# A change to a kernel

A Trainium2 kernel in raw Bass. Each change is traced through the code before it is run; then its result is given, and at the end why.

## The inputs

From the reference program:

~~~python
D_MODEL = 1024
BATCH = 1
SEQ = 256
DEPTH = 2
N_MEM = 256
EPS = 1e-6
ATTN_HEADS = 8
ATTN_KV_HEADS = 2
ATTN_REP = ATTN_HEADS // ATTN_KV_HEADS
ATTN_HEAD_DIM = 64
ATTN_WIDTH = ATTN_HEADS * ATTN_HEAD_DIM
ATTN_KV_WIDTH = ATTN_KV_HEADS * ATTN_HEAD_DIM
WINDOW = 128
ATTN_BLOCK = 128
S5_WIDTH = 512
S5_GROUP = 16
S5_GROUPS = S5_WIDTH // S5_GROUP
S5_STATE = 64
S5_DT_MIN = 0.001
S5_DT_MAX = 0.1
SSD_INNER = D_MODEL
SSD_HEAD_DIM = 64
SSD_HEADS = SSD_INNER // SSD_HEAD_DIM
SSD_GROUPS = 2
SSD_STATE = 64
SSD_CONV = 4
SSD_CHUNK = 128
SSD_CONV_DIM = SSD_INNER + 2 * SSD_GROUPS * SSD_STATE
N_BRANCH = 3
IN_COLS = ATTN_WIDTH + 2 * ATTN_KV_WIDTH + S5_WIDTH + SSD_INNER + SSD_CONV_DIM + SSD_HEADS + N_BRANCH * D_MODEL
XA_HEADS = 4
XA_HEAD_DIM = 64
XA_WIDTH = XA_HEADS * XA_HEAD_DIM
PEER_HEADS = 8
PEER_KEY_DIM = 256
PEER_N_KEYS = 128
PEER_N_EXPERTS = PEER_N_KEYS * PEER_N_KEYS
PEER_TOPK = 16
PEER_TOKEN_BLOCK = 128
~~~

The reference program's inputs, by name, type and shape:

~~~text
x: float32 [1, 256, 1024]
mem: float32 [1, 256, 1024]
norm_mix: float32 [2, 1024]
w_in: float32 [2, 1024, 6672]
attn_sinks: float32 [2, 8]
s5_lambda_re: float32 [2, 32, 64]
s5_lambda_im: float32 [2, 32, 64]
s5_log_dt: float32 [2, 32]
s5_b_re: float32 [2, 32, 64, 16]
s5_b_im: float32 [2, 32, 64, 16]
s5_c_re: float32 [2, 32, 16, 64]
s5_c_im: float32 [2, 32, 16, 64]
s5_d: float32 [2, 512]
s5_glu_a: float32 [2, 512, 1024]
s5_glu_b: float32 [2, 512, 1024]
ssd_conv_w: float32 [2, 4, 1280]
ssd_conv_b: float32 [2, 1280]
ssd_dt_bias: float32 [2, 16]
ssd_a_log: float32 [2, 16]
ssd_d: float32 [2, 16]
ssd_norm: float32 [2, 1024]
w_attn_out: float32 [2, 512, 1024]
w_ssd_out: float32 [2, 1024, 1024]
w_o: float32 [2, 1024, 1024]
norm_xattn: float32 [2, 1024]
norm_mem: float32 [2, 1024]
xa_wq: float32 [2, 1024, 256]
xa_wkv: float32 [2, 1024, 512]
xa_wo: float32 [2, 256, 1024]
norm_ffn: float32 [2, 1024]
peer_wq: float32 [2, 1024, 2048]
peer_k1: float32 [2, 128, 128]
peer_k2: float32 [2, 128, 128]
peer_u: float32 [2, 16384, 1024]
peer_v: float32 [2, 16384, 1024]
norm_final: float32 [1024]
~~~

## The kernel

This version passes the check below. Parts that the changes do not touch are left out, as marked.

~~~python
from contextlib import ExitStack
import math
import numpy as np
import concourse.bass as bass
from concourse import mybir
from concourse.alu_op_type import AluOpType as ALU
F32, F32R, U32, I32 = mybir.dt.float32, mybir.dt.float32r, mybir.dt.uint32, mybir.dt.int32
ACT = mybir.ActivationFunctionType
AX = mybir.AxisListType
P = 128
D = 1024
SEQ = 256
TT = SEQ // P
KT = D // P
HALF = 512
EPS = 1e-6
HEADS, KVH, REP, HD = 8, 2, 4, 64
# ... lines 18 to 20 left out
PH, TOPK, NKEYS = 8, 16, 128
EXPERTS = NKEYS * NKEYS
MAGIC = 12582912.0
TWO_PI = 6.283185
FAR = 1e30
UNIT = 1024
RING = 4
U_QKVUX, U_XK, U_XV, U_Z, U_GAB, U_ATTN, U_GC, U_GLU, U_SSD, U_WO, U_XQ, U_XO = (
    0, 20, 22, 24, 32, 48, 52, 60, 68, 76, 84, 86)
UNITS = 88
J_QKVUX, J_XK, J_XV, J_Z, J_GAB, J_ATTN, J_GC, J_GLU, J_SSD, J_WO, J_XQ, J_XO = (
    0, 10, 11, 12, 16, 24, 28, 32, 40, 44, 48, 49)
JOBS = 53
UNITS_OF_JOB = ([2 * n + 2 for n in range(10)] + [22, 24] + [28, 28, 32, 32] + [34 + 2 * n for n in range(8)]
                + [49, 50, 51, 52] + [54, 56, 58, 60] + [61 + n for n in range(8)] + [70, 72, 74, 76]
                + [80, 80, 84, 84] + [86] + [87, 87, 88, 88])
# ... lines 37 to 43 left out
NPAR = _at
# ... lines 45 to 49 left out
NCONST = _at
SLOTS = 8
ROW = 2 * D
class Signal:
    def __init__(self, sem, per, pre=0):
        self.sem, self.per, self.pre = sem, per, pre
    def at(self, layer, k):
        return layer * self.per + (k + self.pre)
def build(nc, depth, x_d, mem_d, units_d, wq_d, par_d, const_d, gffn_d, gfin_d, table_d, memT_d, out_d):
    ctx = ExitStack()
    with ctx:
        def sb(name, shape, dt=F32):
            return ctx.enter_context(nc.sbuf_tensor(name, shape, dt))
        def sig(name, per, pre=0):
            return Signal(ctx.enter_context(nc.semaphore(name)), per, pre)
        const = sb("const", [P, NCONST])
        par = sb("par", [P, NPAR])
# ... lines 67 to 71 left out
        b_hi, b_lo = sb("b_hi", [P, KT, SEQ], F32R), sb("b_lo", [P, KT, SEQ], F32R)
        wdt_hi, wdt_lo = sb("wdt_hi", [P, P], F32R), sb("wdt_lo", [P, P], F32R)
        arena = sb("arena", [P, SLOTS * ROW])
        gates = sb("gates", [P, 16 * SEQ])
        zs = sb("zs", [P, TT, D])
        uT = sb("uT", [P, 4, SEQ])
        gnat = uT[:, :, :].rearrange("p a b -> p (a b)")
        kvx = sb("kvx", [P, 2 * HALF])
        small = sb("small", [P, 800])
        def cst(name):
            return const[:, CCOLS[name][0]:CCOLS[name][1]]
        def pr(name):
            return par[:, COLS[name][0]:COLS[name][1]]
        def cut(t, start, *shape):
            n = int(np.prod(shape))
            v = t[:, start:start + n]
            if len(shape) == 2:
                v = v.rearrange("p (a b) -> p a b", b=shape[1])
            if len(shape) == 3:
                v = v.rearrange("p (a b c) -> p a b c", b=shape[1], c=shape[2])
            return v
        ident, later, upto = cst("ident"), cst("later"), cst("upto")
        sc0, sc1 = cut(gates, 0, HEADS, P), cut(gates, 1024, HEADS, 2 * P)
        pT0 = cut(gates, 3072, HEADS * P)
        pT1 = cut(arena, 8992, TT, HEADS * P)
# ... lines 97 to 103 stand in the diff
        bb = cut(arena, 15136, 3, 256)
        S5N = 4 * SEQ
        rot_r, rot_i, tmp1, tmp2 = (cut(arena, 4896 + i * S5N, 4, SEQ) for i in range(4))
# ... lines 107 to 112 stand in the diff
        xdec, bN, s0 = cut(arena, 8192, D), cut(arena, 9216, P), cut(arena, 9344, HALF)
        cbm, ytmp = cut(arena, 9856, 4, P), cut(arena, 10368, D)
        sgate = cut(arena, 8192, 2, HALF)
        mergedT = cut(arena, 11392, KT, SEQ)
# ... lines 117 to 129 left out
        def tiny(*shape):
            n = int(np.prod(shape))
            _free[0] += n
            assert _free[0] <= 798
            return cut(small, _free[0] - n, *shape)
# ... lines 135 to 141 stand in the diff
        act_dot, act_gelu, act_w = tiny(16), tiny(16), tiny(16)
# ... lines 143 to 145 left out
        e_i = sb("e_i", [P, 16], I32)
# ... lines 147 to 157 left out
        psum = ctx.enter_context(nc.psum_tensor("psum", [P, 8, HALF], F32))
        PJ, M = [psum[:, i, :] for i in range(2)], [psum[:, i, :] for i in range(2, 8)]
        const_in = sig("const_in", 0, 0)
        x_in, mem_in = sig("x_in", 0), sig("mem_in", 0)
        par_in = sig("par_in", 16)
# ... lines 163 to 167 left out
        ms_ready, root_ready = sig("ms_ready", 4, 1), sig("root_ready", 4, 1)
        xn_ready = sig("xn_ready", 8, 2)
        xT_full, hT_ready = sig("xT_full", 16, 4), sig("hT_ready", 16, 4)
        hi_ready, lo_ready, unit_used = sig("hi_ready", UNITS), sig("lo_ready", UNITS), sig("unit_used", UNITS)
        proj_free = [sig("proj_free0", 27), sig("proj_free1", 26)]
        score_full, score_read = sig("score_full", 4), sig("score_read", 1)
        max_ready, exp_ready, p_ready = sig("max_ready", 2), sig("exp_ready", 2), sig("p_ready", 2)
# ... lines 175 to 182 stand in the diff
        bu_full, bu_read, state_ready, y_full = sig("bu_full", 4), sig("bu_read", 4), sig("state_ready", 4), sig("y_full", 4)
        ys5_pre, ys5_gelu, ys5_ready = sig("ys5_pre", 4), sig("ys5_gelu", 1), sig("ys5_ready", 1)
# ... lines 185 to 189 left out
        cb_full, cb_ready = sig("cb_full", 1), sig("cb_ready", 1)
# ... lines 191 to 197 stand in the diff
        hn_ready = sig("hn_ready", 1)
# ... lines 199 to 205 left out
        row_used = sig("row_used", PH * TT * TOPK)
        peer_added = sig("peer_added", PH * TT)
        gather_go = sig("gather_go", 0)
        routed = sig("routed", PH)
# ... lines 210 to 220 stand in the diff
            sp.dma_start(memT_d.rearrange("p (k t) -> p k t", k=KT), memT0).then_inc(memT_out.sem, 16)
            sp.wait_ge(memT_out.sem, 16)
            with sp.Fori(0, depth) as L:
                sp.wait_ge(hT_ready.sem, hT_ready.at(L, 4))
# ... lines 225 to 296 left out
        def _(pe):
# ... lines 298 to 337 left out
            with pe.Fori(0, depth) as L:
# ... lines 339 to 355 left out
                def columns_T(j, n, src):
                    out = job(j)
                    for i in range(2):
                        tile_T(out[:, i * SEQ:(i + 1) * SEQ], unit(n + i), 0, KT, src).then_inc(unit_used.sem, 1)
                def narrow_T(j, n, k0):
                    out, w = job(j), unit(n)
                    for i in range(2):
                        m = tile_T(out[:, i * SEQ:(i + 1) * SEQ], w, i, 4, bT, k0)
                    m.then_inc(unit_used.sem, 1)
# ... lines 365 to 401 left out
                def s5_inputs(c):
                    if c == 0:
                        pe.wait_ge(zT_ready.sem, zT_ready.at(L, 2))
                    else:
                        pe.wait_ge(bu_read.sem, bu_read.at(L, c))
                    for part in range(2):
                        for b in range(4):
                            r = slice(32 * b, 32 * b + 32)
                            m = nc.tensor.matmul(M[b][:, part * SEQ:(part + 1) * SEQ], Zflat[part][r, c * P:(c + 1) * P],
                                                 uT[r, c, :], start=True, stop=True)
                    m.then_inc(bu_full.sem, 1)
                def s5_outputs(c):
                    pe.wait_ge(state_ready.sem, state_ready.at(L, c + 1))
                    if c >= 2:
                        pe.wait_ge(ys5_pre.sem, ys5_pre.at(L, c - 1))
                    for part, (mat, val) in enumerate(((Cr, xr_), (Ci, xi_))):
                        for b in range(4):
                            m = nc.tensor.matmul(M[4 + c % 2][32 * b:32 * b + 32, 0:SEQ], mat[:, 4 * c + b, :],
# ... lines 420 to 432 stand in the diff
                        k = (kt % 4) * SEQ
                        m = product(out[:, tt * SEQ:(tt + 1) * SEQ], both(bT, ALLP, kt, slice(tt * P, (tt + 1) * P)),
# ... lines 435 to 448 stand in the diff
                        t = nc.tensor.transpose(M[2 + G][:, j * P:(j + 1) * P], sc0[:, 4 * G + j, :], ident)
                    t.then_inc(pT_full.sem, 1)
                pe.wait_ge(ys5_pre.sem, ys5_pre.at(L, 4))
# ... lines 452 to 538 left out
                for g in range(2):
                    m = nc.tensor.matmul(M[g][:, :], xbcC[64 * g:64 * g + 64, 9, P:SEQ], s0[64 * g:64 * g + 64, :],
# ... lines 541 to 549 stand in the diff
# ... lines 550 to 592 left out
        def _(act):
            A = nc.scalar.activation
# ... lines 595 to 601 stand in the diff
                A(hs, frac, ACT.Sin, scale=TWO_PI / 2)
                act.drain()
# ... lines 604 to 609 stand in the diff
                    for n in range(made[0], min(upto, UNITS)):
                        act.wait_ge(unit_in[n % RING].sem, unit_in[n % RING].at(L, 16 * (n // RING + 1)))
                        if n >= RING:
                            act.wait_ge(unit_used.sem, unit_used.at(L, n - RING + 1))
                        A(w_hi[:, n % RING, :], ring[:, n % RING, :], ACT.Copy).then_inc(hi_ready.sem, 1)
                        made[0] = n + 1
                def evac(j, out, func=ACT.Copy, **kw):
                    weights_hi(UNITS_OF_JOB[j] + 3)
                    act.wait_ge(unit_used.sem, unit_used.at(L, UNITS_OF_JOB[j]))
                    n = out.shape
                    src = PJ[j % 2][:, :] if len(n) == 2 else PJ[j % 2][:, :].rearrange("p (a b) -> p a b", a=n[1])
                    A(out, src, func, **kw).then_inc(proj_free[j % 2].sem, 1)
# ... lines 622 to 637 stand in the diff
                        A(phi[:, b, :], cst("time"), ACT.Copy, scale=th2pi[:, 4 * c + b:4 * c + b + 1])
                    act.drain()
                    A(turn, phi, ACT.Copy, bias=MAGIC).then_inc(phi_ready.sem, 1)
                def trig(c):
                    act.wait_ge(frac_ready.sem, frac_ready.at(L, c + 1))
# ... lines 643 to 655 stand in the diff
                    for h in range(HEADS):
# ... lines 657 to 685 stand in the diff
# ... lines 686 to 720 left out
                for n in range(4):
                    freed = proj_free[(J_ATTN + n) % 2]
                    act.wait_ge(freed.sem, freed.at(L, (J_ATTN + n) // 2 + 1))
                    evac(J_GC + n, gT[:, 2 * n:2 * n + 2, :], ACT.Sigmoid)
# ... lines 725 to 735 stand in the diff
                norm_root(ms_ready.at(L, 3), 1)
# ... lines 737 to 744 left out
                for tt in range(TT):
                    for kb in range(TT):
                        act.wait_ge(pTx_full.sem, pTx_full.at(L, 2 * tt + kb + 1))
# ... lines 748 to 754 stand in the diff
                def peer_out(h):
                    act.wait_ge(qh_full.sem, qh_full.at(L, h + 1))
                    A(qh, PJ[0][:, :].rearrange("p (a t) -> p a t", a=2), ACT.Copy).then_inc(qh_ready.sem, 1)
                    act.wait_ge(sk_full.sem, sk_full.at(L, h + 1))
                    A(sk, PJ[1][:, :].rearrange("p (r k) -> p r k", r=4), ACT.Copy).then_inc(sk_ready.sem, 1)
                def peer_exp(h, tt):
                    act.wait_ge(top_ready.sem, top_ready.at(L, h * TT + (tt + 1)))
# ... lines 762 to 768 stand in the diff
                        A(act_gelu[:, k:k + 1], act_dot[:, k:k + 1], ACT.Gelu_apprx_tanh)
                        act.drain()
                        A(act_w[:, k:k + 1], act_gelu[:, k:k + 1], ACT.Copy, scale=gcur[:, tt, k:k + 1])
                        act.drain()
                        if n >= 4:
                            act.wait_ge(row_used.sem, row_used.at(L, h * (TT * TOPK) + (n - 3)))
# ... lines 775 to 793 stand in the diff
        def _(dve):
            V = nc.vector
# ... lines 796 to 807 stand in the diff
                for tt in range(TT):
                    if gain is None:
                        TS(xn[:, tt, :], src[:, tt, :], rstd[:, tt:tt + 1], None, ALU.mult).then_inc(xn_ready.sem, 1)
# ... lines 811 to 822 stand in the diff
                        src = M[2 * tt + half][:, :].rearrange("p (i t) -> p i t", i=4)
                        if gain is None:
                            i = cut_in_two(h_hi[:, ks, ts], h_lo[:, ks, ts], src)
                        else:
                            TTn(h_hi[:, ks, ts], src, bc(gain[:, ks], 2, [P, 4, P]), ALU.mult)
                            dve.drain()
                            for k in range(4):
                                kt = 4 * half + k
# ... lines 831 to 838 stand in the diff
                for half in range(2):
                    dve.wait_ge(xT_full.sem, 2 * tt + half + 1)
# ... lines 841 to 843 left out
# ... lines 844 to 868 stand in the diff
                    V.max(topv[:, r, 0:8], sk[:, r, :])
# ... lines 870 to 920 left out
            def publish(L, h, tt):
# ... lines 922 to 925 left out
                V.tensor_copy(idx[:, tt, :], idx_next[:, tt, :]).then_inc(idx_ready.sem, 1)
                dve.drain()
# ... lines 928 to 936 stand in the diff
                        s = k % SLOTS
                        dve.wait_ge(row_in[s].sem, row_in[s].at(L, h * (16 * TT * TOPK // SLOTS) + 16 * (n // SLOTS + 1)))
# ... lines 939 to 947 left out
                        if more and k == 7:
# ... lines 949 to 954 stand in the diff
                        i = TTn(x[:, tt, c], x[:, tt, c], M[2 * tt + half][:, :], ALU.add)
# ... lines 956 to 958 left out
# ... lines 959 to 984 stand in the diff
                TS(nr, ar, -1.0, None, ALU.add)
# ... lines 986 to 1007 left out
# ... lines 1008 to 1013 stand in the diff
# ... lines 1014 to 1028 left out
                dve.drain()
# ... lines 1030 to 1052 stand in the diff
                        ys5_pre.sem, 1)
                for c in range(4):
# ... lines 1055 to 1057 left out
                    TTn(rot_r, br, C, ALU.mult)
# ... lines 1059 to 1066 stand in the diff
                    dve.drain()
                    for v in (rot_r, rot_i):
# ... lines 1069 to 1074 stand in the diff
                    TTn(xr_, rot_r, C, ALU.mult)
                    TTn(tmp1, rot_i, S, ALU.mult)
                    TTn(xi_, rot_r, S, ALU.mult)
                    TTn(tmp2, rot_i, C, ALU.mult)
# ... lines 1079 to 1086 stand in the diff
                dve.wait_ge(proj_free[0].sem, proj_free[0].at(L, 5))
                V.tensor_copy(eid[:, 1:2], layer_base)
                dve.drain()
                for k in range(4):
                    for c in range(10):
                        src = xbcT[:, c, k:k + SEQ]
                        if k == 0:
                            TS(xbcC[:, c, :], src, cw[:, c, 0:1], pr("convb")[:, c:c + 1], ALU.mult, ALU.add)
                        else:
# ... lines 1096 to 1108 stand in the diff
                TTn(dts, M[5][:, 0:32].rearrange("p (t h) -> p t h", t=TT), bc(pr("dtb"), 1, [P, TT, 16]), ALU.add)
                dve.drain()
                TS(sp_d, dts, -1.0, None, ALU.mult)
# ... lines 1112 to 1117 stand in the diff
                TS(sp_a, sp_d, -1.0, 1e-30, ALU.add, ALU.add)
# ... lines 1119 to 1136 left out
                for c in range(2):
# ... lines 1138 to 1165 left out
                    if c == 1:
# ... lines 1167 to 1170 left out
                                "p (h d) -> p h d", h=8), bc(eac1[:, 8 * g:8 * g + 8], 2, [P, 8, HD]), ALU.mult)
# ... lines 1172 to 1191 stand in the diff
                    TTn(yv, PJ[(J_SSD + i) % 2][:, :].rearrange("p (a t) -> p a t", a=2),
                        gT[:, 2 * i:2 * i + 2, :], ALU.mult).then_inc(proj_free[(J_SSD + i) % 2].sem, 1)
# ... lines 1194 to 1222 left out
                for tt in range(TT):
                    dve.wait_ge(ox_full.sem, ox_full.at(L, tt + 1))
# ... lines 1225 to 1230 stand in the diff
                dve.drain()
                dve.wait_ge(gnat_in.sem, gnat_in.at(L, 16))
# ... lines 1233 to 1239 stand in the diff
                    routing_halves(0, tt)
# ... lines 1241 to 1250 stand in the diff
            dve.wait_ge(gnat_in.sem, gnat_in.at(depth, 16))
# ... lines 1252 to 1266 left out
def lay_out(a, depth):
    f = lambda n: np.asarray(a[n])[:depth]
    w_in = f("w_in")
    L = depth
# ... lines 1271 to 1273 left out
    def by_tiles(w, per):
        t = tiles(w)
        l, n, p, k, c = t.shape
        return t.reshape(l, n // per, per, p, k * c).transpose(0, 1, 3, 2, 4).reshape(l, n // per, P, UNIT)
# ... lines 1278 to 1283 left out
    u, z, xbc = w_in[:, :, 768:1280], w_in[:, :, 1280:2304], w_in[:, :, 2304:3584]
# ... lines 1285 to 1291 stand in the diff
# ... lines 1292 to 1297 left out
    par = np.zeros((L + 1, P, NPAR), np.float32)
# ... lines 1299 to 1339 left out
~~~

## The check

Each version is built for the chip and then run in the instruction-level simulator with its race detector on. The run must end, and the outputs must be finite and agree with the reference within bounds. A version can fail by a data race, a semaphore race, a deadlock, NaN or inf, wrong values, a read of memory that it has not written, or a refusal by the build. The simulator fills memory that was never written with NaN and refuses most reads of bytes that still belong to an earlier tile.

## Change 1, to the kernel above

~~~diff
--- before.py
+++ after.py
@@ -97,7 +97,6 @@
         gT = cut(gates, 0, 16, SEQ)
         qT, kT, vN = cut(arena, 4896, REP, SEQ), cut(arena, 5920, SEQ), cut(arena, 2048, TT, P)
         kxT, vx = cut(kvx, 0, 2, SEQ), cut(kvx, HALF, TT, SEQ)
-        memT = cut(arena, 7968, KT, SEQ)
         Zr, Zi, Cr, Ci = (cut(arena, 512 * i, S5TILES, 32) for i in range(4))
         Zflat = [cut(arena, 512 * i, 4 * P) for i in range(2)]
         xbcT, xbcC = cut(arena, 2304, 10, SEQ + 3), cut(arena, 13824, 10, SEQ)
@@ -107,6 +106,7 @@
         sn, cs = [cut(arena, 8992 + i * S5N, 4, SEQ) for i in (0, 2)], [cut(arena, 8992 + i * S5N, 4, SEQ) for i in (1, 3)]
         phi, turn = cut(arena, 13088, 4, SEQ), cut(arena, 14112, 4, SEQ)
         xflat = xn[:, :, :].rearrange("p a b -> p (a b)")
+        memT = cut(xflat, 0, KT, SEQ)
         xr_, xi_ = cut(xflat, 0, 4, SEQ), cut(xflat, S5N, 4, SEQ)
         xsn, xdt = cut(arena, 0, TT, D), cut(arena, 2048, TT, D)
         adU, decayE = cut(arena, 4096, SSDH, P), cut(arena, 6144, SSDH, P)
@@ -135,7 +135,7 @@
         ssq, ms, root, rstd = tiny(2), tiny(2), tiny(2), tiny(2)
         mx, nmx, sums, sinkd, esink = tiny(2, 8), tiny(2, 8), tiny(2, 8), tiny(2, 8), tiny(2, 8)
         dts5, la, th, mag, ar, ai, nr, den, wr, wi, t16a, t16b, th2pi = (tiny(16) for _ in range(13))
-        ang, e_n, e_f, e_p, sn16, cs16 = (tiny(16) for _ in range(6))
+        ang, e_n, e_f, e_p, sn16, cs16, hs16 = (tiny(16) for _ in range(7))
         dts, ad, sp_a, sp_e, sp_l, sp_d = (tiny(TT, 16) for _ in range(6))
         nega, dec0, eac1 = tiny(16), tiny(16), tiny(16)
         mxx, sumx = tiny(2, 4), tiny(2, 4)
@@ -175,8 +175,9 @@
         pT_full, pT_ready = sig("pT_full", 6), sig("pT_ready", 6)
         o_full, oT_ready = sig("o_full", 2), sig("oT_ready", 2)
         memT_in, hm_ready, wdt_ready = sig("memT_in", 16), sig("hm_ready", 1), sig("wdt_ready", 1)
+        wdt_rounded = sig("wdt_rounded", 1)
         memT_made, memT_out = sig("memT_made", 0), sig("memT_out", 0)
-        s5_arg, s5_trig = sig("s5_arg", 1), sig("s5_trig", 1)
+        s5_arg, s5_trig = sig("s5_arg", 1, 1), sig("s5_trig", 1, 1)
         bb_ready, frames_ready = sig("bb_ready", 1), sig("frames_ready", 1)
         zT_full, zT_ready = sig("zT_full", 2), sig("zT_ready", 2)
         phi_ready, frac_ready, trig_ready = sig("phi_ready", 4), sig("frac_ready", 4), sig("trig_ready", 4)
@@ -191,7 +192,7 @@
         adU_ready, diff_full, decay_ready = sig("adU_ready", 2), sig("diff_full", 8), sig("decay_ready", 8)
         w_ready, xdec_ready, yd_full, yd_read = sig("w_ready", 2), sig("xdec_ready", 1), sig("yd_full", 2), sig("yd_read", 2)
         s0_full, s0_ready, yo_full = sig("s0_full", 1), sig("s0_ready", 1), sig("yo_full", 1)
-        sg_ready, sg_used = sig("sg_ready", 4), sig("sg_used", 4)
+        sg_used = sig("sg_used", 4)
         merged_ready = sig("merged_ready", 1)
         sx_full, mxx_ready, expx_ready, px_ready = sig("sx_full", 2), sig("mxx_ready", 2), sig("expx_ready", 2), sig("px_ready", 2)
         pTx_full, pTx_ready, ox_full, ox_ready = sig("pTx_full", 4), sig("pTx_ready", 4), sig("ox_full", 2), sig("ox_ready", 2)
@@ -210,11 +211,11 @@
         block = ctx.enter_context(nc.Block())
         @block.sync
         def _(sp):
-            sp.dma_start(const[:, :], const_d).then_inc(const_in.sem, 16)
+            sp.dma_start(par[:, :], par_d[0]).then_inc(par_in.sem, 16)
             sp.dma_start(arena[:, 0:TT * D].rearrange("p (t d) -> p t d", t=TT),
                          mem_d.rearrange("b (t p) d -> p (b t) d", p=P)).then_inc(mem_in.sem, 16)
             sp.dma_start(x[:, :, :], x_d.rearrange("b (t p) d -> p (b t) d", p=P)).then_inc(x_in.sem, 16)
-            sp.dma_start(par[:, :], par_d[0]).then_inc(par_in.sem, 16)
+            sp.dma_start(const[:, :], const_d).then_inc(const_in.sem, 16)
             for n in range(RING):
                 sp.dma_start(ring[:, n, :], units_d[n]).then_inc(unit_in[n].sem, 16)
             sp.wait_ge(memT_made.sem, 1)
@@ -420,13 +421,18 @@
                                                  val[:, b, :], start=(part == 0), stop=(part == 1))
                     m.then_inc(y_full.sem, 1)
                 s5_inputs(0)
-                for n in range(5, 7):
+                columns_T(J_QKVUX + 5, U_QKVUX + 10, hT)
+                s5_inputs(1)
+                for n in range(6, 8):
                     columns_T(J_QKVUX + n, U_QKVUX + 2 * n, hT)
-                s5_inputs(1)
-                for n in range(7, 10):
+                s5_outputs(0)
+                s5_inputs(2)
+                for n in range(8, 10):
                     columns_T(J_QKVUX + n, U_QKVUX + 2 * n, hT)
+                s5_outputs(1)
                 pe.wait_ge(hm_ready.sem, hm_ready.at(L, 1))
                 columns_T(J_XK, U_XK, bT)
+                s5_inputs(3)
                 out, halves = job(J_XV), (unit(U_XV), unit(U_XV + 1))
                 for tt in range(TT):
                     for kt in range(KT):
@@ -435,14 +441,10 @@
                                     both(halves[kt // 4], ALLP, slice(k, k + SEQ)), kt == 0, kt == KT - 1)
                         if tt == TT - 1 and kt % 4 == 3:
                             m.then_inc(unit_used.sem, 1)
-                s5_outputs(0)
-                s5_inputs(2)
+                s5_outputs(2)
                 rows_N([job(J_Z), job(J_Z + 1)], U_Z, 4, 2, HALF, hT)
-                s5_outputs(1)
-                s5_inputs(3)
+                s5_outputs(3)
                 rows_N([job(J_Z + 2), job(J_Z + 3)], U_Z + 4, 4, 2, HALF, hT)
-                s5_outputs(2)
-                s5_outputs(3)
                 pe.wait_ge(p_ready.sem, p_ready.at(L, 1))
                 for G in range(KVH):
                     for j in range(REP):
@@ -541,9 +543,11 @@
                                          start=True, stop=True)
                 m.then_inc(yo_full.sem, 1)
                 pe.wait_ge(ys5_ready.sem, ys5_ready.at(L, 1))
-                for i in range(8):
+                for i in range(4):
                     narrow_T(J_GLU + i, U_GLU + i, 4)
                 transposes(lambda k: xn_ready.at(L, 2 + k), xT_full)
+                for i in range(4, 8):
+                    narrow_T(J_GLU + i, U_GLU + i, 4)
                 pe.wait_ge(hT_ready.sem, hT_ready.at(L, 8))
                 for i in range(4):
                     columns_T(J_SSD + i, U_SSD + 2 * i, hT)
@@ -595,7 +599,6 @@
             def norm_root(need, done):
                 act.wait_ge(ms_ready.sem, need)
                 A(root, ms, ACT.Sqrt).then_inc(root_ready.sem, 1)
-            norm_root(1, 1)
             def sin_cos(frac, s, c, hs, sign):
                 A(s, frac, ACT.Sin, scale=sign * TWO_PI)
                 act.drain()
@@ -604,6 +607,11 @@
                 A(hs, hs, ACT.Square)
                 act.drain()
                 return A(c, hs, ACT.Copy, scale=-2.0, bias=1.0)
+            def s5_angles(need):
+                act.wait_ge(s5_arg.sem, need)
+                sin_cos(ang, sn16, cs16, hs16, 1.0).then_inc(s5_trig.sem, 1)
+            s5_angles(1)
+            norm_root(1, 1)
             with act.Fori(0, depth) as L:
                 made = [0]
                 def weights_hi(upto):
@@ -622,16 +630,7 @@
                 act.wait_ge(par_in.sem, par_in.at(L, 16))
                 weights_hi(RING)
                 norm_root(ms_ready.at(L, 1), 1)
-                A(wdt_hi[:, :], pr("wdt"), ACT.Copy)
-                act.wait_ge(s5_arg.sem, s5_arg.at(L, 1))
-                sin_cos(ang, sn16, cs16, e_p, 1.0).then_inc(s5_trig.sem, 1)
-                evac(0, qT[:, 0:2, :], scale=HD ** -0.5)
-                evac(1, qT[:, 2:4, :], scale=HD ** -0.5)
-                weights_hi(UNITS_OF_JOB[2] + 3)
-                act.wait_ge(unit_used.sem, unit_used.at(L, UNITS_OF_JOB[2]))
-                A(kT, PJ[0][:, 0:SEQ], ACT.Copy)
-                A(vN, PJ[0][:, SEQ:2 * SEQ].rearrange("p (a b) -> p a b", a=TT), ACT.Copy).then_inc(
-                    proj_free[0].sem, 1)
+                A(wdt_hi[:, :], pr("wdt"), ACT.Copy).then_inc(wdt_rounded.sem, 1)
                 def turns(c):
                     act.drain()
                     for b in range(4):
@@ -643,13 +642,23 @@
                     if c >= 2:
                         act.wait_ge(state_ready.sem, state_ready.at(L, c - 1))
                     sin_cos(turn, sn[c % 2], cs[c % 2], turn, -1.0).then_inc(trig_ready.sem, 1)
+                turns(0)
+                trig(0)
+                evac(0, qT[:, 0:2, :], scale=HD ** -0.5)
+                evac(1, qT[:, 2:4, :], scale=HD ** -0.5)
+                weights_hi(UNITS_OF_JOB[2] + 3)
+                act.wait_ge(unit_used.sem, unit_used.at(L, UNITS_OF_JOB[2]))
+                A(kT, PJ[0][:, 0:SEQ], ACT.Copy)
+                A(vN, PJ[0][:, SEQ:2 * SEQ].rearrange("p (a b) -> p a b", a=TT), ACT.Copy).then_inc(
+                    proj_free[0].sem, 1)
+                turns(1)
                 evac(3, uT[:, 0:2, :])
                 evac(4, uT[:, 2:4, :])
                 for part in range(2):
                     act.wait_ge(zT_full.sem, zT_full.at(L, part + 1))
                     A(Zflat[part], M[part][:, :], ACT.Copy).then_inc(zT_ready.sem, 1)
-                act.wait_ge(bb_ready.sem, bb_ready.at(L, 1))
-                turns(0)
+                trig(1)
+                turns(2)
                 for tt in range(TT):
                     act.wait_ge(max_ready.sem, max_ready.at(L, tt + 1))
                     s = (sc0, sc1)[tt]
@@ -657,29 +666,25 @@
                         A(s[:, h, :], s[:, h, :], ACT.Exp, bias=nmx[:, tt, h:h + 1], accum_out=sums[:, tt, h:h + 1])
                     A(esink[:, tt, :], sinkd[:, tt, :], ACT.Exp).then_inc(exp_ready.sem, 1)
                     evac(5 + tt, xbcT[:, 2 * tt:2 * tt + 2, 3:3 + SEQ])
-                trig(0)
-                turns(1)
                 evac(7, xbcT[:, 4:6, 3:3 + SEQ])
+                trig(2)
+                turns(3)
                 evac(8, xbcT[:, 6:8, 3:3 + SEQ])
-                trig(1)
-                turns(2)
                 evac(9, xbcT[:, 8:10, 3:3 + SEQ])
+                trig(3)
                 evac(J_XK, kxT)
                 evac(J_XV, vx)
-                trig(2)
-                turns(3)
                 evac(J_Z, zs[:, 0, 0:HALF], ACT.Silu)
                 evac(J_Z + 1, zs[:, 1, 0:HALF], ACT.Silu)
-                trig(3)
+                act.wait_ge(ys5_pre.sem, ys5_pre.at(L, 4))
+                A(b_hi[:, 4:8, :], uT[:, :, :], ACT.Gelu_apprx_tanh)
+                act.drain()
+                A(uT[:, :, :], uT[:, :, :], ACT.Gelu_apprx_tanh).then_inc(ys5_gelu.sem, 1)
                 evac(J_Z + 2, zs[:, 0, HALF:D], ACT.Silu)
                 evac(J_Z + 3, zs[:, 1, HALF:D], ACT.Silu)
                 for G in range(2):
                     act.wait_ge(pT_full.sem, pT_full.at(L, G + 1))
                     A(pT0[:, G * HALF:(G + 1) * HALF], M[2 + G][:, :], ACT.Copy).then_inc(pT_ready.sem, 1)
-                act.wait_ge(ys5_pre.sem, ys5_pre.at(L, 4))
-                A(b_hi[:, 4:8, :], uT[:, :, :], ACT.Gelu_apprx_tanh)
-                act.drain()
-                A(uT[:, :, :], uT[:, :, :], ACT.Gelu_apprx_tanh).then_inc(ys5_gelu.sem, 1)
                 act.wait_ge(dt_arg.sem, dt_arg.at(L, 1))
                 A(sp_e, sp_a, ACT.Exp, scale=-1.0)
                 A(nega, pr("alog"), ACT.Exp).then_inc(dt_exp.sem, 1)
@@ -725,11 +730,9 @@
                 for i in range(4):
                     if i >= 2:
                         act.wait_ge(sg_used.sem, sg_used.at(L, i - 1))
-                    evac(J_GLU + 2 * i + 1, sgate[:, i % 2, :], ACT.Sigmoid)
-                    act.drain()
-                    A(small[:, 799:800], small[:, 799:800], ACT.Copy).then_inc(sg_ready.sem, 1)
-                    act.drain()
-                norm_root(ms_ready.at(L, 2), 1)
+                    evac(J_GLU + 2 * i, sgate[:, i % 2, :], ACT.Sigmoid)
+                    if i == 0:
+                        norm_root(ms_ready.at(L, 2), 1)
                 weights_hi(U_WO + 3)
                 act.wait_ge(merged_ready.sem, merged_ready.at(L, 1))
                 weights_hi(U_XQ + 3)
@@ -748,7 +751,6 @@
                         A(pTx[:, tt, :, :].rearrange("p h k -> p (h k)")[:, kb * HALF:(kb + 1) * HALF],
                           M[(4, 0)[tt] + kb][:, :], ACT.Copy).then_inc(pTx_ready.sem, 1)
                 assert made[0] == UNITS
-                norm_root(ms_ready.at(L, 4), 1)
                 def peer_hi(h):
                     act.wait_ge(wq_in.sem, wq_in.at(L, h * 16 + 16))
                     A(w_hi[:, 0:2, :], wq, ACT.Copy).then_inc(wq_hi.sem, 1)
@@ -762,7 +764,7 @@
                     A(gnext[:, tt, :], gnext[:, tt, :], ACT.Exp, accum_out=psum16[:, tt:tt + 1])
                     A(small[:, 799:800], small[:, 799:800], ACT.Copy).then_inc(topexp_ready.sem, 1)
                     act.drain()
-                def peer_weights(h, tt, more):
+                def peer_weights(h, tt, more, convert):
                     for k in range(TOPK):
                         n = tt * TOPK + k
                         act.wait_ge(dot_ready.sem, dot_ready.at(L, h * (TT * TOPK) + (n + 1)))
@@ -775,19 +777,28 @@
                         A(diag[:, k % 4, :], ident, ACT.Copy, scale=act_w[:, k:k + 1]).then_inc(diag_ready.sem, 1)
                         if k == 12 and more:
                             peer_exp(h + 1, tt)
+                        if k == 10 and convert and tt == 0:
+                            peer_hi(h + 2)
+                    if not more and tt == 0:
+                        s5_angles(s5_arg.at(L, 1))
+                def peer_of(h, convert):
+                    peer_out(h + 1)
+                    for tt in range(TT):
+                        peer_weights(h, tt, True, convert)
+                    act.wait_ge(row_used.sem, row_used.at(L, (h + 1) * (TT * TOPK)))
+                    A(small[:, 798:799], small[:, 798:799], ACT.Copy)
+                act.wait_ge(unit_used.sem, unit_used.at(L, U_XO))
                 peer_hi(0)
+                norm_root(ms_ready.at(L, 4), 1)
                 peer_out(0)
                 peer_exp(0, 0)
                 peer_exp(0, 1)
-                with act.Fori(0, PH - 1) as h:
-                    peer_hi(h + 1)
-                    peer_out(h + 1)
-                    for tt in range(TT):
-                        peer_weights(h, tt, True)
-                    act.wait_ge(row_used.sem, row_used.at(L, (h + 1) * (TT * TOPK)))
-                    A(small[:, 798:799], small[:, 798:799], ACT.Copy)
-                for tt in range(TT):
-                    peer_weights(PH - 1, tt, False)
+                peer_hi(1)
+                with act.Fori(0, PH - 2) as h:
+                    peer_of(h, True)
+                peer_of(PH - 2, False)
+                for tt in range(TT):
+                    peer_weights(PH - 1, tt, False, False)
                 act.drain()
             norm_root(ms_ready.at(depth, 1), 1)
         @block.vector
@@ -796,12 +807,13 @@
             TS, TTn, STT = V.tensor_scalar, V.tensor_tensor, V.scalar_tensor_tensor
             def bc(ap, axis, shape):
                 return ap.unsqueeze(axis).to_broadcast(shape)
-            def norm(src, root_at, gain=None, extra=None):
+            def norm_sums(src):
                 for tt in range(TT):
                     V.tensor_tensor_reduce(out=xn[:, tt, :], in0=src[:, tt, :], in1=src[:, tt, :], scale=1.0, scalar=0.0,
                                            op0=ALU.mult, op1=ALU.add, accum_out=ssq[:, tt:tt + 1])
                 dve.drain()
                 TS(ms, ssq, 1.0 / D, EPS, ALU.mult, ALU.add).then_inc(ms_ready.sem, 1)
+            def norm_rows(src, root_at, gain=None):
                 dve.wait_ge(root_ready.sem, root_at)
                 V.reciprocal(rstd, root)
                 dve.drain()
@@ -811,12 +823,15 @@
                     else:
                         i = STT(xn[:, tt, :], src[:, tt, :], rstd[:, tt:tt + 1], gain, ALU.mult, ALU.mult)
                         i.then_inc(xn_ready.sem, 1)
+            def norm(src, root_at, gain=None):
+                norm_sums(src)
+                norm_rows(src, root_at, gain)
             def cut_in_two(hi, lo, v):
                 V.tensor_copy(hi, v)
                 dve.drain()
                 return TTn(lo, v, hi.bitcast(F32), ALU.subtract)
-            def norm_T(full_at, gain):
-                for tt in range(TT):
+            def norm_T(full_at, gain, tiles=range(TT)):
+                for tt in tiles:
                     for half in range(2):
                         dve.wait_ge(xT_full.sem, full_at(2 * tt + half + 1))
                         ks, ts = slice(4 * half, 4 * half + 4), slice(tt * P, (tt + 1) * P)
@@ -831,8 +846,40 @@
                                 i = STT(h_lo[:, kt, ts], src[:, k, :], gain[:, kt:kt + 1],
                                         h_hi[:, kt, ts].bitcast(F32), ALU.mult, ALU.subtract)
                         i.then_inc(hT_ready.sem, 1)
+            def exp_exact(out, z):
+                TS(e_n, z, 1.4426950408889634, MAGIC, ALU.mult, ALU.add)
+                dve.drain()
+                TS(e_n, e_n, MAGIC, -126.0, ALU.subtract, ALU.max)
+                dve.drain()
+                TS(e_n, e_n, 127.0, None, ALU.min)
+                dve.drain()
+                STT(e_f, e_n, -0.693359375, z, ALU.mult, ALU.add)
+                dve.drain()
+                STT(e_f, e_n, 2.12194440e-4, e_f, ALU.mult, ALU.add)
+                TS(e_i[:, :], e_n, 127.0, 8388608.0, ALU.add, ALU.mult)
+                dve.drain()
+                TS(e_p, e_f, 1.0 / 5040, None, ALU.mult)
+                for c in (1 / 720, 1 / 120, 1 / 24, 1 / 6, 0.5, 1.0):
+                    dve.drain()
+                    STT(e_p, e_p, c, e_f, ALU.add, ALU.mult)
+                dve.drain()
+                STT(out, e_p, 1.0, e_i[:, :].bitcast(F32), ALU.add, ALU.mult)
+                dve.drain()
+            def s5_small():
+                exp_exact(dts5, pr("ldt"))
+                TTn(la, pr("lr"), dts5, ALU.mult)
+                TTn(th, pr("li"), dts5, ALU.mult)
+                dve.drain()
+                TS(th2pi, th, 1.0 / (2 * math.pi), None, ALU.mult)
+                dve.drain()
+                TS(t16a, th2pi, MAGIC, MAGIC, ALU.add, ALU.subtract)
+                dve.drain()
+                TTn(ang, th2pi, t16a, ALU.subtract).then_inc(s5_arg.sem, 1)
+                exp_exact(mag, la)
             V.memset(layer_base, 0.0)
             V.memset(small[:, 798:800], 0.0)
+            dve.wait_ge(par_in.sem, 16)
+            s5_small()
             dve.wait_ge(mem_in.sem, 16)
             norm(memN, 1)
             for tt in range(TT):
@@ -844,25 +891,6 @@
             V.tensor_copy(eid[:, 3:4], layer_base).then_inc(memT_made.sem, 1)
             dve.wait_ge(const_in.sem, 16)
             dve.wait_ge(x_in.sem, 16)
-            def exp_exact(out, z):
-                TS(e_n, z, 1.4426950408889634, MAGIC, ALU.mult, ALU.add)
-                dve.drain()
-                TS(e_n, e_n, MAGIC, -126.0, ALU.subtract, ALU.max)
-                dve.drain()
-                TS(e_n, e_n, 127.0, None, ALU.min)
-                dve.drain()
-                STT(e_f, e_n, -0.693359375, z, ALU.mult, ALU.add)
-                dve.drain()
-                STT(e_f, e_n, 2.12194440e-4, e_f, ALU.mult, ALU.add)
-                TS(e_i[:, :], e_n, 127.0, 8388608.0, ALU.add, ALU.mult)
-                dve.drain()
-                TS(e_p, e_f, 1.0 / 5040, None, ALU.mult)
-                for c in (1 / 720, 1 / 120, 1 / 24, 1 / 6, 0.5, 1.0):
-                    dve.drain()
-                    STT(e_p, e_p, c, e_f, ALU.add, ALU.mult)
-                dve.drain()
-                STT(out, e_p, 1.0, e_i[:, :].bitcast(F32), ALU.add, ALU.mult)
-                dve.drain()
             def routing_halves(h, tt):
                 for half in range(2):
                     r = 2 * tt + half
@@ -928,9 +956,7 @@
             def query_rest(L, h):
                 dve.wait_ge(wq_hi.sem, wq_hi.at(L, h + 1))
                 TTn(w_lo[:, 0:TT, :], wq, w_hi[:, 0:TT, :].bitcast(F32), ALU.subtract).then_inc(wq_lo.sem, 1)
-            def peer_head(L, h, more):
-                if more:
-                    query_rest(L, h + 1)
+            def peer_head(L, h, more, convert):
                 for tt in range(TT):
                     for k in range(TOPK):
                         n = tt * TOPK + k
@@ -949,6 +975,11 @@
                             routing_pairs(h + 1, tt)
                         if more and k == 11:
                             routing_experts(h + 1, tt)
+                        if convert and tt == 0 and k == 13:
+                            query_rest(L, h + 2)
+                        if not more and tt == 0 and k == 3:
+                            dve.wait_ge(par_in.sem, par_in.at(L, 32))
+                            s5_small()
                     for half in range(2):
                         c = slice(half * HALF, (half + 1) * HALF)
                         dve.wait_ge(row_used.sem, row_used.at(L, h * (TT * TOPK) + (tt + 1) * TOPK))
@@ -959,26 +990,18 @@
             with dve.Fori(0, depth) as L:
                 dve.drain()
                 norm(x, root_ready.at(L, 1))
-                dve.wait_ge(par_in.sem, par_in.at(L, 16))
                 norm_T(lambda k: xT_full.at(L, k), pr("g_mix"))
-                exp_exact(dts5, pr("ldt"))
-                TTn(la, pr("lr"), dts5, ALU.mult)
-                TTn(th, pr("li"), dts5, ALU.mult)
-                dve.drain()
-                TS(th2pi, th, 1.0 / (2 * math.pi), None, ALU.mult)
-                dve.drain()
-                TS(t16a, th2pi, MAGIC, MAGIC, ALU.add, ALU.subtract)
-                dve.drain()
-                TTn(ang, th2pi, t16a, ALU.subtract)
-                exp_exact(mag, la)
-                V.tensor_copy(e_f, ang).then_inc(s5_arg.sem, 1)
+                def fractions(c):
+                    dve.wait_ge(phi_ready.sem, phi_ready.at(L, c + 1))
+                    STT(turn, turn, MAGIC, phi, ALU.subtract, ALU.subtract).then_inc(frac_ready.sem, 1)
+                fractions(0)
                 TTn(t16a, pr("lr"), pr("lr"), ALU.mult)
                 TTn(t16b, pr("li"), pr("li"), ALU.mult)
                 dve.drain()
                 TTn(den, t16a, t16b, ALU.add)
                 dve.drain()
                 V.reciprocal(den, den)
-                dve.wait_ge(s5_trig.sem, s5_trig.at(L, 1))
+                dve.wait_ge(s5_trig.sem, s5_trig.at(L, 0))
                 TTn(ar, mag, cs16, ALU.mult)
                 TTn(ai, mag, sn16, ALU.mult)
                 dve.drain()
@@ -1008,6 +1031,7 @@
                 TTn(b3(bb[:, 2, :]), bre, wi3, ALU.mult)
                 dve.drain()
                 TTn(bb[:, 1, :], bb[:, 1, :], bb[:, 2, :], ALU.add).then_inc(bb_ready.sem, 1)
+                dve.wait_ge(wdt_rounded.sem, wdt_rounded.at(L, 1))
                 TTn(wdt_lo[:, :], pr("wdt"), wdt_hi[:, :].bitcast(F32), ALU.subtract).then_inc(wdt_ready.sem, 1)
                 for G in range(KVH):
                     dve.wait_ge(score_full.sem, score_full.at(L, G + 1))
@@ -1030,23 +1054,12 @@
                 for tt in range(TT):
                     TTn(sinkd[:, tt, :], pr("sinks"), mx[:, tt, :], ALU.subtract)
                     TS(nmx[:, tt, :], mx[:, tt, :], -1.0, None, ALU.mult).then_inc(max_ready.sem, 1)
+                fractions(1)
                 dve.wait_ge(memT_in.sem, memT_in.at(L, 16))
                 TTn(memT, memT, bc(pr("g_mem"), 2, [P, KT, SEQ]), ALU.mult)
                 dve.drain()
                 cut_in_two(b_hi[:, :, :], b_lo[:, :, :], memT).then_inc(hm_ready.sem, 1)
                 dve.drain()
-                def fractions(c):
-                    dve.wait_ge(phi_ready.sem, phi_ready.at(L, c + 1))
-                    STT(turn, turn, MAGIC, phi, ALU.subtract, ALU.subtract).then_inc(frac_ready.sem, 1)
-                fractions(0)
-                for tt in range(TT):
-                    dve.wait_ge(exp_ready.sem, exp_ready.at(L, tt + 1))
-                    TTn(sums[:, tt, :], sums[:, tt, :], esink[:, tt, :], ALU.add)
-                    dve.drain()
-                    V.reciprocal(sums[:, tt, :], sums[:, tt, :])
-                    dve.drain()
-                    s = (sc0, sc1)[tt]
-                    TTn(s, s, bc(sums[:, tt, :], 2, [P, HEADS, P * (tt + 1)]), ALU.mult).then_inc(p_ready.sem, 1)
                 def s5_out(c):
                     dve.wait_ge(y_full.sem, y_full.at(L, c + 1))
                     STT(uT[:, c, :], uT[:, c, :], pr("s5d")[:, c:c + 1], M[4 + c % 2][:, 0:SEQ], ALU.mult, ALU.add).then_inc(
@@ -1059,8 +1072,6 @@
                     TTn(tmp1, br, S, ALU.mult)
                     TTn(tmp2, bi, S, ALU.mult)
                     TTn(rot_i, bi, C, ALU.mult).then_inc(bu_read.sem, 1)
-                    if c < 3:
-                        fractions(c + 1)
                     dve.drain()
                     TTn(rot_r, rot_r, tmp2, ALU.add)
                     TTn(rot_i, rot_i, tmp1, ALU.subtract)
@@ -1069,6 +1080,8 @@
                         for b in range(4):
                             V.tensor_tensor_scan(v[:, b, :], mag[:, 4 * c + b:4 * c + b + 1].to_broadcast([P, SEQ]),
                                                  v[:, b, :], 0.0, ALU.mult, ALU.add)
+                    if c < 2:
+                        fractions(c + 2)
                     if c >= 1:
                         s5_out(c - 1)
                     dve.drain()
@@ -1079,8 +1092,16 @@
                     dve.drain()
                     TTn(xr_, xr_, tmp1, ALU.subtract)
                     TTn(xi_, xi_, tmp2, ALU.add).then_inc(state_ready.sem, 1)
-                    dve.drain()
-                s5_out(3)
+                    if c == 0:
+                        for tt in range(TT):
+                            dve.wait_ge(exp_ready.sem, exp_ready.at(L, tt + 1))
+                            TTn(sums[:, tt, :], sums[:, tt, :], esink[:, tt, :], ALU.add)
+                            dve.drain()
+                            V.reciprocal(sums[:, tt, :], sums[:, tt, :])
+                            dve.drain()
+                            s = (sc0, sc1)[tt]
+                            TTn(s, s, bc(sums[:, tt, :], 2, [P, HEADS, P * (tt + 1)]), ALU.mult).then_inc(p_ready.sem, 1)
+                    dve.drain()
                 V.memset(xbcT[:, :, 0:3], 0.0)
                 cw = pr("convw").rearrange("p (c k) -> p c k", k=4)
                 dve.wait_ge(proj_free[1].sem, proj_free[1].at(L, 5))
@@ -1096,13 +1117,14 @@
                             i = STT(xbcC[:, c, :], src, cw[:, c, k:k + 1], xbcC[:, c, :], ALU.mult, ALU.add)
                             if k == 3 and c in (4, 9):
                                 i.then_inc(conv_ready.sem, 1)
+                    if k == 0:
+                        s5_out(3)
                     dve.drain()
                 def attention_out(tt):
                     dve.wait_ge(o_full.sem, o_full.at(L, tt + 1))
                     ts = slice(tt * P, (tt + 1) * P)
                     cut_in_two(b_hi[:, 0:4, ts], b_lo[:, 0:4, ts],
                                M[4][:, :].rearrange("p (j t) -> p j t", j=4)).then_inc(oT_ready.sem, 1)
-                attention_out(0)
                 dve.wait_ge(ys5_gelu.sem, ys5_gelu.at(L, 1))
                 TTn(b_lo[:, 4:8, :], uT[:, :, :], b_hi[:, 4:8, :].bitcast(F32), ALU.subtract).then_inc(ys5_ready.sem, 1)
                 dve.wait_ge(dt_full.sem, dt_full.at(L, 1))
@@ -1112,6 +1134,7 @@
                 dve.drain()
                 TTn(sp_a, sp_d, dts, ALU.max).then_inc(dt_arg.sem, 1)
                 TS(dts, dts, 0.0, None, ALU.max)
+                attention_out(0)
                 dve.wait_ge(dt_exp.sem, dt_exp.at(L, 1))
                 TS(sp_d, sp_e, 1.0, None, ALU.add).then_inc(dt_one.sem, 1)
                 dve.drain()
@@ -1172,20 +1195,27 @@
                         dve.drain()
                         TTn(xn[:, 1, :], xn[:, 1, :], ytmp, ALU.add)
                         dve.drain()
+                def s5_branch(i):
+                    jb, ja = J_GLU + 2 * i, J_GLU + 2 * i + 1
+                    dve.wait_ge(proj_free[jb % 2].sem, proj_free[jb % 2].at(L, jb // 2 + 1))
+                    dve.wait_ge(unit_used.sem, unit_used.at(L, UNITS_OF_JOB[ja]))
+                    TTn(ytmp[:, 0:HALF], PJ[ja % 2][:, :], sgate[:, i % 2, :], ALU.mult).then_inc(proj_free[ja % 2].sem, 1)
+                    dve.drain()
+                    yv = ytmp[:, 0:HALF].rearrange("p (a t) -> p a t", a=2)
+                    TTn(yv, yv, gT[:, 8 + 2 * i:10 + 2 * i, :], ALU.mult).then_inc(sg_used.sem, 1)
+                    dve.drain()
+                    m = mergedT[:, 2 * i:2 * i + 2, :]
+                    TTn(m, m, yv, ALU.add)
+                    dve.drain()
                 TTn(zs[:, :, :], xn[:, :, :], zs[:, :, :], ALU.mult)
-                for i in range(4):
-                    dve.wait_ge(sg_ready.sem, sg_ready.at(L, i + 1))
-                    dve.wait_ge(unit_used.sem, unit_used.at(L, UNITS_OF_JOB[J_GLU + 2 * i]))
-                    TTn(ytmp[:, 0:HALF], PJ[0][:, :], sgate[:, i % 2, :], ALU.mult).then_inc(proj_free[0].sem, 1)
-                    dve.drain()
-                    TTn(ytmp[:, 0:HALF].rearrange("p (a t) -> p a t", a=2), ytmp[:, 0:HALF].rearrange(
-                        "p (a t) -> p a t", a=2), gT[:, 8 + 2 * i:10 + 2 * i, :], ALU.mult).then_inc(sg_used.sem, 1)
-                    dve.drain()
-                    TTn(mergedT[:, 2 * i:2 * i + 2, :], mergedT[:, 2 * i:2 * i + 2, :],
-                        ytmp[:, 0:HALF].rearrange("p (a t) -> p a t", a=2), ALU.add)
-                    dve.drain()
-                norm(zs, root_ready.at(L, 2))
-                norm_T(lambda k: xT_full.at(L, 4 + k), pr("g_ssd"))
+                dve.drain()
+                norm_sums(zs)
+                s5_branch(0)
+                norm_rows(zs, root_ready.at(L, 2))
+                s5_branch(1)
+                for tt in range(TT):
+                    norm_T(lambda k: xT_full.at(L, 4 + k), pr("g_ssd"), (tt,))
+                    s5_branch(2 + tt)
                 for i in range(4):
                     dve.wait_ge(unit_used.sem, unit_used.at(L, UNITS_OF_JOB[J_SSD + i]))
                     yv = ytmp[:, 0:HALF].rearrange("p (a t) -> p a t", a=2)
@@ -1225,6 +1255,7 @@
                     ts = slice(tt * P, (tt + 1) * P)
                     cut_in_two(b_hi[:, 0:2, ts], b_lo[:, 0:2, ts],
                                M[2 + tt][:, 0:2 * P].rearrange("p (j t) -> p j t", j=2)).then_inc(ox_ready.sem, 1)
+                query_rest(L, 0)
                 for c in range(2):
                     for tt in range(TT):
                         add_to_x(J_XO + 2 * c + tt, tt, c)
@@ -1233,7 +1264,6 @@
                 V.tensor_copy(eid[:, 3:4], layer_base)
                 norm(x, root_ready.at(L, 4), gain=gnat)
                 norm_T(lambda k: xT_full.at(L, 12 + k), None)
-                query_rest(L, 0)
                 dve.wait_ge(sk_ready.sem, sk_ready.at(L, 1))
                 V.tensor_copy(eid[:, 0:1], layer_base).then_inc(hn_ready.sem, 1)
                 for tt in range(TT):
@@ -1241,10 +1271,13 @@
                     routing_pairs(0, tt)
                     routing_experts(0, tt)
                     publish(L, 0, tt)
-                with dve.Fori(0, PH - 1) as h:
-                    peer_head(L, h, True)
-                    dve.drain()
-                peer_head(L, PH - 1, False)
+                query_rest(L, 1)
+                with dve.Fori(0, PH - 2) as h:
+                    peer_head(L, h, True, True)
+                    dve.drain()
+                peer_head(L, PH - 2, True, False)
+                dve.drain()
+                peer_head(L, PH - 1, False, False)
                 dve.drain()
                 TS(layer_base, layer_base, float(EXPERTS), None, ALU.add)
                 dve.drain()
@@ -1285,7 +1318,7 @@
     wdt, gat = w_in[:, :, 3584:3600], w_in[:, :, 3600:6672]
     wao = f("w_attn_out").reshape(L, KVH, REP, HD, D).transpose(0, 2, 1, 3, 4).reshape(L, 512, D)
     wkv = f("xa_wkv")
-    glu = np.stack([by_tiles(f("s5_glu_a"), 2), by_tiles(f("s5_glu_b"), 2)], 2).reshape(L, -1, P, UNIT)
+    glu = np.stack([by_tiles(f("s5_glu_b"), 2), by_tiles(f("s5_glu_a"), 2)], 2).reshape(L, -1, P, UNIT)
     units = np.concatenate([
         by_tiles(np.concatenate([q, k, v, u, xbc], 2), 1), by_tiles(wkv[:, :, :256], 1), by_rows(wkv[:, :, 256:], 4, 256),
         by_rows(z, 2, 512), by_tiles(gat[:, :, :2 * D], 1), by_tiles(wao, 2), by_tiles(gat[:, :, 2 * D:], 1), glu,
~~~

### Trace

1. Diff inventory.
 - `memT` moves from arena 7968 to `xflat`.
 - `hs16` adds 16 words of `small`; `wdt_rounded` is new; `s5_arg`/`s5_trig` get pre 1; `sg_ready` goes.
 - SP loads `par` first and `const` last.
 - PE: jobs 5 to 9, XK, XV, Z and `s5_inputs`/`s5_outputs` interleave differently; GLU transposes move between jobs 35 and 36.
 - ACT: `s5_angles` in prologue and last head; `turns`/`trig` earlier; gelu before Z+2; GLU sigmoid on even jobs; `peer_hi` earlier.
 - DVE: `norm` split, `s5_small` moved, `fractions` earlier, softmax scaling inside c=0, `s5_out(3)` inside the convolution, `attention_out(0)` after `dt_arg`, `s5_branch`, `query_rest` two heads ahead, loop `PH - 2`.
 - Host: GLU b units before a.

2. Do the new bytes of `memT` clash? It has 8*256 = 2048 words, all of `xn`. SP waits `hT_ready.at(L, 4)` at the loop top; that increment follows `xT_full`, so PE has read `xn`. The DMA line itself is left out. DVE waits `memT_in`, multiplies, cuts and drains before c=0 writes `xr_`/`xi_` there. The next `xn` write needs PE finished with `xr_`; `s5_out(3)` waits `y_full` 4 first. Arena 8992 on is thus free for `sn[0]` during the `memT` work.

3. S5 counts. Prologue: `s5_arg` is 1, `s5_angles(1)` gives `s5_trig` 1, and layer 0 waits `s5_trig.at(0, 0)` = 1. Head 7 of layer 0 raises `s5_arg` to 2 and ACT waits `at(0, 1)` = 0+1+1 = 2. Layer 1 waits 2. `ang` is rewritten only after DVE waited on `s5_trig`. `exp_exact(mag, la)` uses `e_p`, while ACT now uses `hs16`: no overlap.

4. Parameters. DVE waits 16, and later `par_in.at(L, 32)` = 32 and 48. The host array has L+1 rows, so the last load is zeros: exp gives 1, sin 0, all finite. Could that wait hang? The SP lines issuing the reload are left out. The removed layer-top DVE wait is covered by this earlier one. On ACT, `ang` is signalled at k = 3 of tile 0, and ACT asks for it after k = 15, so no cycle.

5. Does early `turns(0)` read `const` unguarded? `norm_root(ms_ready.at(L, 1), 1)` precedes it, and DVE waited `const_in` before that `ms`. `th2pi` is written, then drained, before `ang` raises `s5_arg`. Phi/turn at 13088 to 15136 held gather rows in the last layer; DVE makes its last add to `x` only after `row_used` for all 32, then gives `ms_ready`. The removed `bb_ready` wait leaves `bb` at 15136, just past turn. Other scratch there would be in lines not printed.

6. Phi/turn reuse. `turns(1)` follows `trig(0)`, which waited `frac_ready` 1. `turns(2)` follows `trig(1)` and `turns(3)` follows `trig(2)` the same way. `trig(2)` overwrites `sn[0]` after `state_ready` 1, `trig(3)` overwrites `sn[1]` after 2.

7. Does the interleaving deadlock? DVE gives `fractions(1)`, then c=0 needs `bu_full` 1 and sends `bu_read` 1 before it waits `exp_ready`. PE does job 5, takes `bu_read` 1, does jobs 6 and 7, then `s5_outputs(0)` on `state_ready` 1. ACT passes `trig(1)`, both exps, evac 5, 6, 7, then `trig(2)` on frac 3 (c=0) and state 1. c=1 takes `phi_ready` 4 from `turns(3)`, which waits for nothing of c=1. Then `y_full` 1, state 2, `s5_outputs(1)`. `s5_inputs(3)` takes `bu_read` 3 from c=2, `s5_outputs(2)` state 3, and c=3 takes `y_full` 3. The chain moves forward.

8. Weights. Evac 5 makes units to 14, evac 6 to 16, evac 7 to 18, evac 8 to 20, evac 9 to 22, XK to 24. Job 9 needs 19, XK 21, XV 23: each is made by an evac that waits only for earlier jobs.

9. `s5_out(3)` versus gelu. ACT waits `ys5_pre` 4 before Z+2. DVE needs both `proj_free` counts at 5 (jobs through 9) and `y_full` 4; PE issues `s5_outputs(3)` before the Z+2 rows. No cycle. `b_hi[:, 4:8]` is written after evac XV, so PE is done with the memory operand. `xbcC` covers turn, but DVE passed trig 4. Convolution k=0 writes other bytes than `uT`.

10. `wdt_lo` reads ACT's `wdt_hi`; `wdt_rounded.at(L, 1)` replaces the old implied order.

11. `attention_out(0)` after `dt_full`: could PE need `oT_ready` 1 before dt? The PE lines are left out. ACT evacuates the later pT groups after `dt_arg`, so the second output already came after dt; only M[5] carries dt and M[4] the attention output. No printed line makes a cycle.

12. GLU. Stack b, a matches sigmoid on jobs 32, 34, 36, 38. DVE waits `proj_free[0].at(L, 17)` for job 32 (jobs 0 to 32 even are 17) and `unit_used` 62 for job 33. `proj_free[1]` now gets DVE's increment, keeping totals 27 and 26. PE job 35 needs `s5_branch(0)`, which needs job 33 and evac 32. Transposes need `norm_rows`, whose root ACT makes right after evac 32. Job 37 needs branch 1; `s5_branch(2)` needs 37 and evac 36; evac 36 waits `sg_used` 1. Job 39 needs branch 2, branch 3 needs 39 and evac 38. `sgate` slot reuse is held by `sg_used`, raised after the drain behind the read. Units: evac 38 makes 69 and SSD's first job needs 69.

13. Does `norm_sums(zs)` read unfinished data? A drain was added after the product. `h_hi` is rewritten only after `xT_full`, which PE signals after its gate jobs. The Trainium skill's PSUM page makes two engines in one bank a collision; DVE reads PJ[1] while ACT reads PJ[0], different banks.

14. Peer weights. ACT waits `unit_used.at(L, 86)`, so units 84 and 85 in slots 0 and 1 are spent before `peer_hi(0)`; units 86, 87 occupy 2 and 3. `query_rest(L, 0)` follows `wq_hi`. When SP issues that first wq load is not printed. `peer_hi(h + 2)` at k=10 comes after `peer_out(h + 1)` saw `qh_full` h+2, so PE is off both slots; DVE asks at k=13, after feeding ACT's k=10 dot. Heads: 0 and 1 explicit, 2 to 7 by h = 0..5. `peer_head(PH - 2, True, False)` converts none. Count 8.

15. `tiny` space: printed names sum to 712 after the change against 798, with three lines unseen, so the total cannot be formed.

16. Nothing printed fails. The riskiest new access is ACT's early write of phi, turn and `sn[0]`, closed by `norm_root(ms_ready.at(L, 1), 1)` and by `memT` leaving the arena. The remaining risk lies in unseen SP triggers, PE's dt position and scratch. The forecast is a pass.

Verdict before the run: it passes the check (chance of passing: 75 in 100).

### Result

The version passed the check.

## Why change 1 passed

A near version failed with a data race:

~~~text
RaceCondition: Single-core race (core 0)
WRITE(arena) without proper synchronization with prior op WRITE(arena) that updates memT_in to 16, but this WRITE only waited on memT_in >= 0. The prior op is SDMA packets on HWDGE queue of SP (qSPDynamicHW) engines 0,1,2,3,4,5,6,7,8,9,10,11,12,13,14,15 (#9 on engine 0).
Prior Instruction I-73 :  SP DMACopy wait:S[hT_ready]>=R[SP_tmp_70] out=[dt.float32@arena_set+7968:[[16384, 128], [1, 2048]]] in=[dt.float32@memT_scratch_set:[[2048, 128], [1, 2048]]] queue=qSPDynamicHW mode=Copy oob_is_err=True cce_op=AluOpType.bypass single_packet=False ant_dge_precooked=True  update:S[memT_in]+=16
[cut]
~~~

From that version to this one:

~~~diff
--- before.py
+++ after.py
@@ -98,5 +98,4 @@
         qT, kT, vN = cut(arena, 4896, REP, SEQ), cut(arena, 5920, SEQ), cut(arena, 2048, TT, P)
         kxT, vx = cut(kvx, 0, 2, SEQ), cut(kvx, HALF, TT, SEQ)
-        memT = cut(arena, 7968, KT, SEQ)
         Zr, Zi, Cr, Ci = (cut(arena, 512 * i, S5TILES, 32) for i in range(4))
         Zflat = [cut(arena, 512 * i, 4 * P) for i in range(2)]
@@ -108,4 +107,5 @@
         phi, turn = cut(arena, 13088, 4, SEQ), cut(arena, 14112, 4, SEQ)
         xflat = xn[:, :, :].rearrange("p a b -> p (a b)")
+        memT = cut(xflat, 0, KT, SEQ)
         xr_, xi_ = cut(xflat, 0, 4, SEQ), cut(xflat, S5N, 4, SEQ)
         xsn, xdt = cut(arena, 0, TT, D), cut(arena, 2048, TT, D)
~~~

The easiest place to break is ACT's early `trig(0)`. In the near version `memT` is `cut(arena, 7968, KT, SEQ)`, words 7968 to 10016, and `sn[0]` starts at 8992 with 1024 words, so it lies wholly inside the upper half. SP's load of `memT` waits only on `hT_ready` (I-73) and raises `memT_in`. `trig(0)` waits for `frac_ready`, which DVE now gives through `fractions(0)` before its `memT_in` wait. The message says the later arena write "only waited on memT_in >= 0". Its printed part does not name that write; it is likely `A(s, frac, ACT.Sin, ...)` into `sn[0]`. In the earlier passing kernel `fractions(0)` stood after DVE's `memT_in` wait, which ordered `trig(0)` behind the load.

This version keeps the early `trig(0)` but sets `memT = cut(xflat, 0, KT, SEQ)`, 2048 words of `xn`. The load starts after `hT_ready.at(L, 4)`, whose increments follow `xT_full`, when PE has read `xn`. DVE's `memT_in` wait stands before its multiply and before `xr_` and `xi_` reuse those bytes.

The deciding rule, from the message and the code: a write over a DMA's destination must be ordered behind that DMA's completion, here through its semaphore `memT_in`. The DMA skill page likewise takes only the full increment as landed data.

On a chip. No chip run of this version is shown, and a pass in the simulator leaves that open.

The trace in hindsight. The forecast was right. Step 2 decided it, with "Arena 8992 on is thus free for `sn[0]` during the `memT` work", and step 16 named the same access as the riskiest. That step puts `norm_root(ms_ready.at(L, 1), 1)` beside the move; the wait covers the gather rows, while the move alone closes the near version's race.

Step 4 (the `par` reload), step 11 (later pT groups and the PE position of dt), step 14 (the first `wq` load) and step 15 (the space total) rest on left-out lines. The pass settles these for the simulator: no hang, no race, and the space suffices.

To carry over. When an engine's write into a shared arena is moved ahead of the step that used to order it, list every DMA destination overlapping those words and check that the write still follows that DMA's completion wait, or that the buffer has moved away.
